# A change to a kernel

A Trainium2 kernel in raw Bass. Each change is traced through the code before it is run; then its result is given, and at the end why.

## The inputs

From the reference program:

~~~python
D_MODEL = 1024
BATCH = 1
SEQ = 512
DEPTH = 1
CHUNK = 64
Q_BLOCK = 128
D_MIX = D_MODEL
N_DIFF_HEADS = 4
DIFF_HEAD_DIM = 64
DIFF_V_DIM = 2 * DIFF_HEAD_DIM
D_ATTN = N_DIFF_HEADS * DIFF_V_DIM
D_RNN = D_MIX - D_ATTN
N_RNN_BLOCKS = 8
RNN_BLOCK = D_RNN // N_RNN_BLOCKS
CONV_WIDTH = 4
RG_C = 8.0
ROPE_THETA = 500000.0
ROPE_DIM = DIFF_HEAD_DIM // 4
D_FF = 2816
D_IN_PROJ = 3 * D_ATTN + 2 * D_RNN
EPS = 1e-6
NEG_INF = -1e30
kernel_name = "hybrid_diffattn_rglru_macaron"
_drawn_inputs = setup_inputs
def setup_inputs(seed: int = 0) -> dict:
    key = jax.random.key(seed)
    ks = jax.random.split(key, 26)
    f32 = jnp.float32
    def nrm(k, shape, scale):
        return jax.random.normal(k, shape, f32) * scale
    def gain(k, shape):
        return 1.0 + 0.05 * jax.random.normal(k, shape, f32)
    x = jax.random.normal(ks[0], (BATCH, SEQ, D_MODEL), f32)
    start = jax.random.randint(ks[1], (BATCH, 1), 0, 8 * SEQ, dtype=jnp.int32)
    positions = start + jnp.arange(SEQ, dtype=jnp.int32)[None, :]
    a_init = jax.random.uniform(ks[21], (DEPTH, D_RNN), f32, 0.9, 0.999)
    return {
        "x": x,
        "positions": positions,
        "ffn1_norm": gain(ks[2], (DEPTH, D_MODEL)),
        "ffn1_w_in": nrm(ks[3], (DEPTH, D_MODEL, 2 * D_FF), D_MODEL ** -0.5),
        "ffn1_w_out": nrm(ks[4], (DEPTH, D_FF, D_MODEL), D_FF ** -0.5),
        "mix_norm": gain(ks[5], (DEPTH, D_MODEL)),
        "w_in_proj": nrm(ks[6], (DEPTH, D_MODEL, D_IN_PROJ), D_MODEL ** -0.5),
        "q_norm": gain(ks[7], (DEPTH, DIFF_HEAD_DIM)),
        "k_norm": gain(ks[8], (DEPTH, DIFF_HEAD_DIM)),
        "lambda_q1": nrm(ks[9], (DEPTH, DIFF_HEAD_DIM), 0.1),
        "lambda_k1": nrm(ks[10], (DEPTH, DIFF_HEAD_DIM), 0.1),
        "lambda_q2": nrm(ks[11], (DEPTH, DIFF_HEAD_DIM), 0.1),
        "lambda_k2": nrm(ks[12], (DEPTH, DIFF_HEAD_DIM), 0.1),
        "subln_norm": gain(ks[13], (DEPTH, DIFF_V_DIM)),
        "conv_w": nrm(ks[14], (DEPTH, CONV_WIDTH, D_RNN), CONV_WIDTH ** -0.5),
        "conv_b": nrm(ks[15], (DEPTH, D_RNN), 0.01),
        "rg_w_a": nrm(ks[16], (DEPTH, N_RNN_BLOCKS, RNN_BLOCK, RNN_BLOCK), RNN_BLOCK ** -0.5),
        "rg_b_a": nrm(ks[17], (DEPTH, D_RNN), 0.01),
        "rg_w_x": nrm(ks[18], (DEPTH, N_RNN_BLOCKS, RNN_BLOCK, RNN_BLOCK), RNN_BLOCK ** -0.5),
        "rg_b_x": nrm(ks[19], (DEPTH, D_RNN), 0.01),
        "rg_a_param": jnp.log(a_init) - jnp.log1p(-a_init),
        "w_out_proj": nrm(ks[20], (DEPTH, D_MIX, D_MODEL), D_MIX ** -0.5),
        "ffn2_norm": gain(ks[22], (DEPTH, D_MODEL)),
        "ffn2_w_in": nrm(ks[23], (DEPTH, D_MODEL, 2 * D_FF), D_MODEL ** -0.5),
        "ffn2_w_out": nrm(ks[24], (DEPTH, D_FF, D_MODEL), D_FF ** -0.5),
    }
def setup_inputs(seed=0):
    import zlib
    import numpy as np
    out = dict(_drawn_inputs(seed))
    spreads = {}
    factors = {'lambda_q1': 23.188,
     'lambda_k1': 37.001,
     'conv_b': 6.527,
     'rg_b_a': 64.0,
     'rg_b_x': 47.367,
     'ffn2_norm': 3.29,
     'lambda_q2': 8.0,
     'lambda_k2': 8.0}
    for name, (base, spread) in spreads.items():
        noise = np.random.default_rng([zlib.crc32(name.encode()), seed]).standard_normal(out[name].shape)
        drawn = base * np.exp(spread * noise) if base else spread * noise
        out[name] = __import__('jax').numpy.asarray(drawn.astype(out[name].dtype))
    for name, factor in factors.items():
        out[name] = (out[name] * factor).astype(out[name].dtype)
    return out
~~~

## The kernel

This version passes the check below. Parts that the changes do not touch are left out, as marked.

~~~python
import math
from contextlib import ExitStack
import numpy as np
import concourse.bass as bass
from concourse import mybir
F32 = mybir.dt.float32
F32R = mybir.dt.float32r
BF16 = mybir.dt.bfloat16
I32 = mybir.dt.int32
ALU = mybir.AluOpType
ACT = mybir.ActivationFunctionType
AX = mybir.AxisListType
# ... lines 13 to 17 left out
MAP_DIM = 64
# ... lines 19 to 29 left out
KT = D_MODEL // P
FT = D_FF // P
TT = SEQ // P
RT = D_RNN // P
HALF_FT = FT // 2
SLOT = KT * 2 * P
IN_COLS = KT * 2 * P
OUT_COLS = HALF_FT * P
MIX_COLS = 4 * SEQ
FFN_IN, FFN_OUT = FT, 2 * KT
C_IN1 = 0
C_OUT1 = C_IN1 + FFN_IN
C_RNN = C_OUT1 + FFN_OUT
C_QKV = C_RNN + RT
C_PROJ = C_QKV + 6
C_IN2 = C_PROJ + 4
C_OUT2 = C_IN2 + FFN_IN
# ... lines 47 to 53 left out
def two_pi_parts():
    rest, parts = 2 * math.pi, []
    for _ in range(4):
        e = math.floor(math.log2(rest))
        unit = 2.0 ** (e - 10)
        part = math.floor(rest / unit) * unit
        parts.append(part)
        rest -= part
    return parts
def build(nc, xT, pos, cols_in, rows_in, bd_in, w_in1, w_out1, w_rnn, w_qkv, w_proj, w_in2, w_out2, out):
    stack = ExitStack()
    with stack:
        def sb(name, shape, dt=F32):
            return stack.enter_context(nc.sbuf_tensor(name, shape, dt))
        def sem(name):
            return stack.enter_context(nc.semaphore(name))
# ... lines 70 to 90 left out
        x, h_hi, h_lo, raw, w_hi, w_lo = (region(name, [P, KT * SEQ], dt, tiles_at + n * KT * KB2) for n, (name, dt) in enumerate((
            ("x", F32), ("h_hi", F32R), ("h_lo", F32R), ("raw", F32), ("w_hi", F32R), ("w_lo", F32R))))
        assert 2 * SLOT == KT * SEQ
# ... lines 94 to 105 left out
        for name, size in (("gt", 4 * KB2), ("xc", 4 * KB2), ("ra", 4 * KB2), ("ib", 4 * KB2),
# ... lines 107 to 110 left out
            at += -(-size // 32) * 32
# ... lines 112 to 133 left out
        ya_lo = region("ya_lo", [P, HEADS * SEQ], F32R, places["kT"])
        bank = [stack.enter_context(nc.psum_tensor(f"bank{i}", [P, SEQ], F32)) for i in range(8)]
        SUM_BANK, COL_BANK = 4, 5
        GATE_BANKS = (4, 5)
        AT_BANK, O_BANK = 4, 5
        PROJECT_STEPS = (2, 4, 5, 6, 8, 9, 10, 12, 13, 14)
        x_landed = [sem(f"x_landed{i}") for i in range(KT)]
        params_landed = [sem("cols_landed"), sem("params_landed")]
        bd_landed = sem("bd_landed")
        quarter_landed = [sem(f"quarter_landed{q}") for q in range(3)]
        quarter_high, quarter_low = sem("quarter_high"), sem("quarter_low")
# ... lines 145 to 150 stand in the diff
        g_done = sem("g_done")
        g_scaled = sem("g_scaled")
        u_scaled = sem("u_scaled")
        silu_made = sem("silu_made")
        prod_made = sem("prod_made")
        act_high, act_low = sem("act_high"), sem("act_low")
        x_updated = sem("x_updated")
        sq_made, sq_added = sem("sq_made"), sem("sq_added")
        h_high, h_low = sem("h_high"), sem("h_low")
        sum_done, root_made, rstd_made = sem("sum_done"), sem("root_made"), sem("rstd_made")
        dve_step = sem("dve_step")
# ... lines 162 to 170 left out
        qk_root, qk_made = sem("qk_root"), sem("qk_made")
        v_done, v_made = sem("v_done"), sem("v_made")
        turned, turned_out = sem("turned"), sem("turned_out")
        s_done, negmax_made, exp_made, a_made = sem("s_done"), sem("negmax_made"), sem("exp_made"), sem("a_made")
        aT_done, aT_made, av_done, o_made = sem("aT_done"), sem("aT_made"), sem("av_done"), sem("o_made")
        o_root, o_scaled, oT_done = sem("o_root"), sem("o_scaled"), sem("oT_done")
        ya_high, ya_low = sem("ya_high"), sem("ya_low")
        p_done, p_added = sem("p_done"), sem("p_added")
        stored = sem("stored")
        def tile(t, k, n=SEQ):
# ... lines 181 to 186 stand in the diff
            else:
                eng.wait_ge(chunk_used, USED(C_QKV + 2 * s + 1))
        EARLY_SQUARES = 3
        UNITS = [(h, qb) for h in range(HEADS) for qb in range(TT)]
        block = stack.enter_context(nc.Block())
        @block.sync
        def _(sp):
            sp.dma_start(cols[:, :], cols_in).then_inc(params_landed[0], 16)
            def load_x(i):
# ... lines 196 to 202 stand in the diff
                part = slice(q * IN_COLS // 4, (q + 1) * IN_COLS // 4)
                sp.dma_start(raw[:, part], w_in1[0:P, part]).then_inc(quarter_landed[q] if q < 3 else raw_landed[0], 16)
                load_x(2 * q + 1)
            load(w_in1, 1, 1, 1, IN_COLS, first=True)
            sp.dma_start(small[:, 0:TT].bitcast(I32), pos).then_inc(params_landed[1], 16)
            sp.dma_start(rows[:, :], rows_in).then_inc(params_landed[1], 16)
            with sp.Fori(1, FFN_IN // 2) as i:
                for s in range(2):
                    load(w_in1, i * 2 + s, i * 2 + (C_IN1 + s), s, IN_COLS)
            for w, count, c0, size in ((w_out1, FFN_OUT, C_OUT1, OUT_COLS), (w_rnn, RT, C_RNN, IN_COLS),
                                       (w_qkv, 6, C_QKV, MIX_COLS), (w_proj, 4, C_PROJ, MIX_COLS),
                                       (w_in2, FFN_IN, C_IN2, IN_COLS), (w_out2, FFN_OUT, C_OUT2, OUT_COLS)):
                with sp.Fori(0, count // 2) as i:
                    for s in range(2):
                        load(w, i * 2 + s, i * 2 + (c0 + s), s, size)
            for k in range(KT):
                sp.wait_ge(x_updated, 2 + 2 * KT + k + 1)
                sp.dma_start(out[k], tile(x, k)).then_inc(stored, 16)
            sp.wait_ge(stored, 16 * KT)
        @block.gpsimd
        def _(pool):
            pool.sem_inc(chunk_used, 2)
            pool.sem_inc(u_scaled, 2)
            pool.sem_inc(x_updated, 2)
            pool.memset(eps[:, :], EPS).then_inc(consts_made, 1)
            pool.memset(ones[:, :], 1.0).then_inc(consts_made, 1)
            freq = np.float32(ROPE_THETA) ** (-np.arange(0, 2 * ROPE_HALF, 2, dtype=np.float32) / np.float32(2 * ROPE_HALF))
            for j in range(ROPE_HALF):
                pool.memset(small[:, 8 + j:9 + j], float(freq[j])).then_inc(consts_made, 1)
            pool.memset(sq_sum[:, :], 0.0).then_inc(consts_made, 1)
            pool.memset(ident[:, :], 0.0).then_inc(pool_step, 1)
# ... lines 234 to 239 stand in the diff
                pool.memset(xrp[:, t * XP:t * XP + CONV - 1], 0.0).then_inc(consts_made, 1)
            pool.memset(mask[:, :], 0.0).then_inc(pool_step, 1)
            pool.wait_ge(pool_step, 2)
# ... lines 243 to 248 stand in the diff
        def _(act):
            tables = [0]
            def bring_table(func):
                act.activation(spare[:, tables[0]:tables[0] + 1], eps[:, :], func)
                tables[0] += 1
# ... lines 254 to 261 stand in the diff
            def square(k, s):
                act.activation(sq[:, s * SEQ:(s + 1) * SEQ], tile(x, k), ACT.Square).then_inc(sq_made, 1)
            def root(n):
                act.wait_ge(sum_done, n)
                act.activation(rstd[:, :], bank[SUM_BANK][:, :], ACT.Sqrt, scale=1.0 / D_MODEL,
                               bias=eps[:, :]).then_inc(root_made, 1)
            def ffn_in_step(f, n, s, size_next):
                if size_next:
                    highs(n + (C_IN1, C_IN2)[f] + 1, 1 - s, size_next)
                act.wait_ge(g_scaled, n + (FT * f + 1))
                part = slice(s * SEQ, (s + 1) * SEQ)
                act.activation(gate_s[f][:, part], gate_s[f][:, part], ACT.Silu).then_inc(silu_made, 1)
                act.wait_ge(prod_made, n + (FT * f + 1))
                act.activation(tile(act_hi[f], n), up_s[f][:, part], ACT.Copy).then_inc(act_high, 1)
            def ffn_out_pair(f, i, sizes):
                for j in range(4):
                    if sizes[j]:
                        highs(i * 4 + ((C_OUT1, C_OUT2)[f] + j + 1), 1 - j % 2, sizes[j])
# ... lines 280 to 285 left out
            def ffn(f, size_next):
                c0 = (C_IN1, C_IN2)[f]
                def squares(first, last):
                    for k in range(first, last):
# ... lines 290 to 294 left out
                highs(c0 + 1, 1, IN_COLS)
# ... lines 296 to 298 left out
                highs(c0 + 2, 0, IN_COLS)
# ... lines 300 to 302 left out
                with act.Fori(1, FFN_IN // 2 - 1) as i:
                    ffn_in_step(f, i * 2, 0, IN_COLS)
                    ffn_in_step(f, i * 2 + 1, 1, IN_COLS)
                ffn_in_step(f, FFN_IN - 2, 0, IN_COLS)
                ffn_in_step(f, FFN_IN - 1, 1, OUT_COLS)
# ... lines 308 to 311 left out
                with act.Fori(0, KT // 2 - 1) as i:
                    ffn_out_pair(f, i, [OUT_COLS] * 4)
                if f == 0:
# ... lines 315 to 317 left out
                    act.activation(small[:, 8:8 + RT], small[:, 4:4 + RT], ACT.Exp, scale=-1.0).then_inc(sp_exp, 1)
                ffn_out_pair(f, KT // 2 - 1, [OUT_COLS] * 3 + [size_next])
            act.wait_ge(consts_made, 1)
            bring_table(ACT.Copy)
            act.wait_ge(params_landed[0], 16)
            for k in range(KT):
                act.wait_ge(x_landed[k], 16)
                gained(k, COL_G1)
                if k % 2 == 0:
                    q = k // 2
                    act.wait_ge(quarter_landed[q] if q < 3 else raw_landed[0], 16)
                    part = slice(q * IN_COLS // 4, (q + 1) * IN_COLS // 4)
                    act.activation(w_hi[:, part], raw[:, part], ACT.Copy).then_inc((quarter_high, high_made)[q % 2], 1)
            ffn(0, MIX_COLS)
            highs(C_RNN + 1, 1, IN_COLS)
            root(2)
            def sigmoids(t):
# ... lines 335 to 340 left out
                act.activation(tile(th, t), tile(ra, t), ACT.Tanh, scale=decay[:, t:t + 1]).then_inc(tanh_made, 1)
                act.activation(tile(ra, t), tile(ra, t), ACT.Exp, scale=decay[:, RT + t:RT + t + 1]).then_inc(tanh_made, 1)
# ... lines 343 to 350 left out
            def y_highs(t):
                act.wait_ge(yr_made, t + 1)
                act.activation(tile(yr_hi, t), tile(ib, t), ACT.Copy).then_inc(yr_high, 1)
            highs(C_RNN + 2, 0, IN_COLS)
            highs(C_RNN + 3, 1, IN_COLS)
            sigmoids(0)
            highs(C_QKV, 0, MIX_COLS)
            sigmoids(1)
            highs(C_QKV + 1, 1, MIX_COLS)
            sigmoids(2)
            highs(C_QKV + 2, 0, MIX_COLS)
            sigmoids(3)
            def qk_squares(s):
                for t in range(TT):
# ... lines 365 to 368 left out
                    act.activation(sq[:, (n % 2) * SEQ:(n % 2 + 1) * SEQ], bank[4 * s + t][:, :], ACT.Square,
                                   scale=small[:, 16 + t:17 + t]).then_inc(qk_sq, 1)
            def qk_root_of(s):
                act.wait_ge(qk_scaled, (s + 1) * TT)
                act.activation(st[:, s * 32:s * 32 + 32], st[:, s * 32:s * 32 + 32], ACT.Sqrt, scale=1.0 / MAP_DIM,
                               bias=eps[:, :]).then_inc(qk_root, 1)
            def turned_heads(dst, s):
                for h in range(0, HEADS, 2):
                    act.wait_ge(turned, s * HEADS + h + 1)
                    act.activation(tile(dst, h), bank[4 + h][:, :], ACT.Copy).then_inc(turned_out, 1)
            act.wait_ge(col_made, 1)
            qk_squares(0)
            highs(C_QKV + 3, 1, MIX_COLS)
            qk_root_of(0)
            roots()
            highs(C_QKV + 4, 0, MIX_COLS)
            gelus()
            qk_squares(1)
            highs(C_QKV + 5, 1, MIX_COLS)
            qk_root_of(1)
            bring_table(ACT.Exp)
            highs(C_PROJ, 0, MIX_COLS)
            turned_heads(qT, 0)
            def take_v(t):
                tile_done(act, v_done, 2, t)
                act.activation(tile(v, t), bank[t][:, :], ACT.Copy, scale=small[:, 16 + t:17 + t]).then_inc(v_made, 1)
# ... lines 395 to 399 left out
            def leave(u):
# ... lines 401 to 405 left out
                act.activation(o[:, qb * D_ATTN + h * V_DIM:qb * D_ATTN + (h + 1) * V_DIM], b[:, 0:P],
                               ACT.Copy).then_inc(o_made, 1)
            def take_aT(u):
# ... lines 409 to 412 left out
                act.activation(aT[:, (u % 2) * SEQ:(u % 2) * SEQ + width], bank[AT_BANK][:, 0:width],
                               ACT.Copy).then_inc(aT_made, 1)
            for u, (h, qb) in enumerate(UNITS):
                width = (qb + 1) * P
                act.wait_ge(negmax_made, u + 1)
                for m in range(2):
# ... lines 419 to 421 left out
                    act.activation(probs[:, at:at + width], bank[(u % 2) * 2 + m][:, 0:width], ACT.Exp,
                                   scale=MAP_DIM ** -0.5, bias=small[:, 32 + 2 * (u % 2) + m:33 + 2 * (u % 2) + m],
# ... lines 424 to 431 left out
                if u == RT:
                    highs(C_PROJ + 1, 1, MIX_COLS)
# ... lines 434 to 438 left out
            act.activation(st[:, 64:80], st[:, 64:80], ACT.Sqrt, scale=1.0 / V_DIM, bias=eps_o[:, :]).then_inc(o_root, 1)
            highs(C_PROJ + 2, 0, MIX_COLS)
            for h in range(HEADS):
                act.wait_ge(oT_done, h + 1)
                act.activation(tile(ya_hi, h), bank[h][:, :], ACT.Copy, scale=sub_gain[:, :]).then_inc(ya_high, 1)
            highs(C_PROJ + 3, 1, MIX_COLS)
            for k in range(KT):
                if k == 4:
                    highs(C_PROJ + 4, 0, IN_COLS)
                act.wait_ge(x_updated, 2 + KT + k + 1)
                gained(k, COL_G2)
                if k >= 2:
                    act.wait_ge(sq_added, 2 * KT + k - 1)
                square(k, k % 2)
            ffn(1, 0)
        @block.vector
        def _(dve):
            links = [0]
            def link(ins):
# ... lines 458 to 468 stand in the diff
                    dve.wait_ge(sq_added, n)
                dve.tensor_tensor(sq_sum[:, :], sq_sum[:, :], sq[:, s * SEQ:(s + 1) * SEQ], ALU.add).then_inc(sq_added, 1)
            def gained(k, n, gain_col):
                dve.wait_ge(h_high, n + 1)
                dve.scalar_tensor_tensor(tile(h_lo, k), tile(x, k), cols[:, bass.ds(k + gain_col, 1)],
                                         tile(h_hi, k).bitcast(F32), ALU.mult, ALU.subtract).then_inc(h_low, 1)
            def reciprocal_root(n):
                dve.wait_ge(root_made, n)
                dve.reciprocal(rstd[:, :], rstd[:, :]).then_inc(rstd_made, 1)
                dve.memset(sq_sum[:, :], 0.0).then_inc(dve_step, 1)
                links[0] += 1
                dve.wait_ge(rstd_made, n)
# ... lines 481 to 488 stand in the diff
                dve.wait_ge(g_done, one)
                dve.tensor_tensor(gate_s[f][:, part], bank[2 * s][:, :], rstd[:, :], ALU.mult).then_inc(g_scaled, 1)
                dve.wait_ge(chunk_used, n + USED((C_IN1, C_IN2)[f]))
                dve.scalar_tensor_tensor(up_s[f][:, part], bank[2 * s + 1][:, :], 0.5, rstd[:, :],
                                         ALU.mult, ALU.mult).then_inc(u_scaled, 1)
                dve.wait_ge(u_scaled, one + 2)
                dve.wait_ge(silu_made, one)
                dve.tensor_tensor(up_s[f][:, part], up_s[f][:, part], gate_s[f][:, part], ALU.mult).then_inc(prod_made, 1)
                dve.wait_ge(act_high, one)
                dve.tensor_tensor(tile(act_lo[f], n), up_s[f][:, part], tile(act_hi[f], n).bitcast(F32),
# ... lines 499 to 506 stand in the diff
                        s = j // 2
                        k = i * 2 + s
                        dve.wait_ge(chunk_used, i * 4 + USED((C_OUT1, C_OUT2)[f] + j))
                        dve.tensor_tensor(tile(x, k), bank[4 + s][:, :], tile(x, k), ALU.add).then_inc(x_updated, 1)
                        if f == 0:
                            gained(k, k + KT, COL_GM)
                            add_square(k + KT, s)
            def angles():
                dve.wait_ge(params_landed[1], 32)
                pos_f, turns = small[:, 32:32 + TT], small[:, 64:64 + TT * ROPE_HALF]
# ... lines 517 to 523 left out
                link(dve.tensor_scalar(turns, angle, 1.0 / (2 * math.pi), ROUND, ALU.mult, ALU.add))
                link(dve.tensor_scalar(turns, turns, -ROUND, None, ALU.add))
                link(dve.tensor_scalar(turns_hi, turns, ROUND * 2.0 ** 11, None, ALU.add))
                link(dve.tensor_scalar(turns_hi, turns_hi, -ROUND * 2.0 ** 11, None, ALU.add))
                link(dve.tensor_tensor(turns, turns, turns_hi, ALU.subtract))
                for part in two_pi_parts():
                    for n in (turns_hi, turns):
                        link(dve.scalar_tensor_tensor(angle, n, -part, angle, ALU.mult, ALU.add))
                link(dve.tensor_scalar(sin[:, :], angle, 3.1415925, -3.1415925, ALU.min, ALU.max))
                dve.tensor_scalar(cos[:, :], sin[:, :], 0.5, None, ALU.mult).then_inc(ang_made, 1)
            def rotation_and_dots():
                dve.wait_ge(sin_made, 2)
                link(dve.tensor_tensor(cos[:, :], cos[:, :], cos[:, :], ALU.mult))
                link(dve.tensor_scalar(cos[:, :], cos[:, :], -2.0, 1.0, ALU.mult, ALU.add))
                for j, (p, q) in enumerate(((ROW_LQ1, ROW_LK1), (ROW_LQ2, ROW_LK2))):
                    link(dve.tensor_tensor(rows[:, bass.ts(p, MAP_DIM)], rows[:, bass.ts(p, MAP_DIM)],
                                           rows[:, bass.ts(q, MAP_DIM)], ALU.mult))
                    link(dve.tensor_reduce(small[:, j:j + 1], rows[:, bass.ts(p, MAP_DIM)], AX.X, ALU.add))
# ... lines 542 to 546 left out
            def lambda_factors():
                dve.wait_ge(lam_exps, 1)
                link(dve.tensor_tensor(small[:, 0:1], small[:, 2:3], small[:, 3:4], ALU.subtract))
                neg_lam, inv_c = small[:, 1:2], map_gain[:, 0:1]
                link(dve.tensor_scalar(neg_lam, small[:, 0:1], LAMBDA_INIT, -1.0, ALU.add, ALU.mult))
# ... lines 552 to 557 left out
            def channel_decay():
                dve.wait_ge(sp_exp, 1)
                e, s1, s2, acc = (small[:, c:c + RT] for c in (8, 12, 24, 28))
                link(dve.tensor_scalar(s1, e, 2.0, None, ALU.add))
                link(dve.reciprocal(s1, s1))
                link(dve.tensor_tensor(s1, s1, e, ALU.mult))
                link(dve.tensor_tensor(s2, s1, s1, ALU.mult))
                TERMS = 8
                link(dve.tensor_scalar(acc, s2, 1.0 / (2 * TERMS + 1), 1.0 / (2 * TERMS - 1), ALU.mult, ALU.add))
                for n in range(TERMS - 2, -1, -1):
                    link(dve.tensor_tensor(acc, acc, s2, ALU.mult))
                    link(dve.tensor_scalar(acc, acc, 1.0 / (2 * n + 1), None, ALU.add))
                link(dve.tensor_tensor(acc, acc, s1, ALU.mult))
                link(dve.scalar_tensor_tensor(acc, acc, 2.0, small[:, 20:20 + RT], ALU.mult, ALU.add))
                link(dve.tensor_scalar(decay[:, 0:RT], acc, RG_C, None, ALU.mult))
                dve.tensor_scalar(decay[:, RT:2 * RT], acc, -RG_C, None, ALU.mult).then_inc(decay_made, 1)
# ... lines 574 to 583 stand in the diff
                with dve.Fori(1, FFN_IN // 2 - 1) as i:
                    ffn_in_step(f, i * 2, 0, IN_COLS)
                    ffn_in_step(f, i * 2 + 1, 1, IN_COLS)
                ffn_in_step(f, FFN_IN - 2, 0, IN_COLS, angles if f == 0 else None)
                ffn_in_step(f, FFN_IN - 1, 1, OUT_COLS)
                ffn_out_pair(f, 0, [OUT_COLS] * 4, {2: rotation_and_dots} if f == 0 else None)
                with dve.Fori(1, KT // 2 - 1) as i:
                    ffn_out_pair(f, i, [OUT_COLS] * 4)
                ffn_out_pair(f, KT // 2 - 1, [OUT_COLS] * 3 + [size_next],
                             {0: lambda_factors, 2: channel_decay} if f == 0 else None)
            dve.wait_ge(params_landed[0], 16)
            dve.wait_ge(consts_made, CONSTS_FIRST)
            for k in range(KT):
                gained(k, k, COL_G1)
                if k % 2 == 0:
                    q = k // 2
                    dve.wait_ge((quarter_high, high_made)[q % 2], q // 2 + 1)
                    part = slice(q * IN_COLS // 4, (q + 1) * IN_COLS // 4)
# ... lines 602 to 608 stand in the diff
                if t >= 2:
                    dve.wait_ge(xc_made, t - 1)
                at = t % 2 * XP
                dve.tensor_tensor(xrp[:, at + CONV - 1:at + XP], bank[6 * (t % 2)][:, :], rstd[:, :],
                                  ALU.mult).then_inc(xr_taken, 1)
            def take_gate(t):
                dve.wait_ge(chunk_used, USED(C_RNN + t))
                dve.tensor_tensor(tile(gt, t), bank[6 * (t % 2) + 1][:, :], rstd[:, :], ALU.mult).then_inc(gate_taken, 1)
            def convolve(t):
                dve.wait_ge(xr_taken, t + 1)
                xr_at = t % 2 * XP
                tap = lambda j: cols[:, COL_CONV + j * RT + t:COL_CONV + j * RT + t + 1]
                link(dve.tensor_scalar(tile(xc, t), xrp[:, xr_at + 3:xr_at + 3 + SEQ], tap(3),
                                       cols[:, COL_CB + t:COL_CB + t + 1], ALU.mult, ALU.add))
                for j in (2, 1):
                    link(dve.scalar_tensor_tensor(tile(xc, t), xrp[:, xr_at + j:xr_at + j + SEQ], tap(j), tile(xc, t),
                                                  ALU.mult, ALU.add))
                dve.scalar_tensor_tensor(tile(xc, t), xrp[:, xr_at:xr_at + SEQ], tap(0), tile(xc, t),
                                         ALU.mult, ALU.add).then_inc(xc_made, 1)
            def variance(t):
# ... lines 629 to 637 left out
                dve.scalar_tensor_tensor(tile(th, t), a2, 1.0, tile(th, t), ALU.add, ALU.mult).then_inc(var_made, 1)
            def scan(t):
                dve.wait_ge(mult_made, t + 1)
                link(dve.tensor_tensor(tile(ib, t), tile(ib, t), tile(th, t), ALU.mult))
                link(dve.tensor_tensor_scan(tile(xc, t), tile(ra, t), tile(ib, t), 0.0, ALU.mult, ALU.add))
                dve.wait_ge(gelu_made, t + 1)
                dve.tensor_tensor(tile(ib, t), tile(xc, t), tile(gt, t), ALU.mult).then_inc(yr_made, 1)
            def y_lows(t):
                dve.wait_ge(yr_high, t + 1)
                dve.tensor_tensor(tile(yr_lo, t), tile(ib, t), tile(yr_hi, t).bitcast(F32), ALU.subtract).then_inc(yr_low, 1)
            dve.wait_ge(consts_made, CONSTS_ALL)
            for t in range(RT):
                take_xr(t)
                if t == 1:
                    dve.wait_ge(col_done, 1)
# ... lines 653 to 663 stand in the diff
                gain = rows[:, bass.ts(row, MAP_DIM)].unsqueeze(1).to_broadcast([P, MAPS, MAP_DIM])
                for t in range(TT):
                    n = s * TT + t
                    dve.wait_ge(qk_sq, n + 1)
                    dve.tensor_reduce(st[:, s * 32 + t * MAPS:s * 32 + (t + 1) * MAPS],
                                      sq[:, (n % 2) * SEQ:(n % 2 + 1) * SEQ].rearrange("p (m d) -> p m d", m=MAPS),
                                      AX.X, ALU.add).then_inc(dve_step, 1)
                    links[0] += 1
                    dve.scalar_tensor_tensor(tile(dst, t).rearrange("p (m d) -> p m d", m=MAPS),
                                             bank[4 * s + t][:, :].rearrange("p (m d) -> p m d", m=MAPS),
                                             small[:, 16 + t:17 + t], gain, ALU.mult, ALU.mult).then_inc(qk_scaled, 1)
                dve.wait_ge(dve_step, links[0])
            def rotate(s, dst):
# ... lines 677 to 688 left out
                dve.tensor_tensor(x1, tmp[0], tmp[1], ALU.subtract).then_inc(dve_step, 1)
                links[0] += 1
                link(dve.tensor_tensor(x2, tmp[2], tmp[3], ALU.add))
                dve.wait_ge(qk_root, s + 1)
                factor = st[:, s * 32:s * 32 + 32]
                link(dve.reciprocal(factor, factor))
                flat = dst[:, :].rearrange("p (m d) -> p m d", m=TT * MAPS)
                dve.tensor_tensor(flat, flat, factor.unsqueeze(2).to_broadcast([P, TT * MAPS, MAP_DIM]),
                                  ALU.mult).then_inc(qk_made, 1)
            def turned_heads(dst, s):
                for h in range(1, HEADS, 2):
# ... lines 700 to 715 stand in the diff
            def projected(j):
                if j % 4 < 3:
                    dve.wait_ge(p_done, j // 4 * 3 + j % 4 + 1)
                else:
                    dve.wait_ge(chunk_used, USED(C_PROJ + j // 4))
                dve.tensor_tensor(tile(x, j), bank[6 + j % 2][:, :], tile(x, j), ALU.add).then_inc(p_added, 1)
            def maxima(u):
                h, qb = UNITS[u]
                width = (qb + 1) * P
                dve.wait_ge(s_done, u + 1)
# ... lines 726 to 733 left out
            def combine(u):
# ... lines 735 to 747 left out
                p0, p1 = (probs[:, ((u % 2) * 2 + m) * SEQ:((u % 2) * 2 + m) * SEQ + width] for m in range(2))
                link(dve.tensor_scalar(a_u, p0, small[:, r:r + 1], None, ALU.mult))
                dve.scalar_tensor_tensor(a_u, p1, small[:, r + 1:r + 2], a_u, ALU.mult, ALU.add).then_inc(a_made, 1)
            N = len(UNITS)
            maxima(0)
            maxima(1)
            for u in range(N):
                combine(u)
                if u + 2 < N:
                    maxima(u + 2)
# ... lines 758 to 765 stand in the diff
            dve.wait_ge(o_root, 1)
            factor = st[:, 64:80]
            link(dve.reciprocal(factor, factor))
            for h in range(HEADS):
                o_h = o[:, :].rearrange("p (t h d) -> p t h d", t=TT, h=HEADS)[:, :, h, :]
                factor_h = factor.rearrange("p (t h) -> p t h", t=TT)[:, :, h:h + 1]
                dve.tensor_tensor(o_h, o_h, factor_h.to_broadcast([P, TT, V_DIM]), ALU.mult).then_inc(o_scaled, 1)
# ... lines 773 to 790 stand in the diff
                    dve.wait_ge(chunk_used, USED(C_PROJ + 2 + k // 4))
                dve.wait_ge(p_added, k + 1)
                dve.tensor_tensor(tile(x, k), bank[k][:, :], tile(x, k), ALU.add).then_inc(x_updated, 1)
                gained(k, 2 * KT + k, COL_G2)
                add_square(2 * KT + k, k % 2)
            ffn(1, 0)
        @block.tensor
        def _(pe):
            def product(dst, stat, mov, first, last):
                (s_hi, s_lo), (m_hi, m_lo) = stat, mov
                pe.matmul(dst, s_hi, m_hi, start=first, stop=False)
                pe.matmul(dst, s_hi, m_lo, start=False, stop=False)
                return pe.matmul(dst, s_lo, m_hi, start=False, stop=last)
# ... lines 804 to 809 stand in the diff
                pe.wait_ge(sq_added, n * KT)
                pe.wait_ge(consts_made, CONSTS_FIRST)
                pe.matmul(bank[SUM_BANK][:, :], ones[:, :], sq_sum[:, :], start=True, stop=True).then_inc(sum_done, 1)
            def in_tile(s, g, dst, done, ks=range(KT)):
                for k in ks:
                    mm = product(dst, weights(s, (2 * k + g) * P), parts(h_hi, h_lo, k * SEQ), k == 0, k == KT - 1)
                    if k == KT - 1:
                        mm.then_inc(done, 1)
            def ffn(f):
                c0 = (C_IN1, C_IN2)[f]
                def first_step():
# ... lines 821 to 828 stand in the diff
                        for g in range(2):
                            mm = product(bank[g][:, :], weights(0, (2 * k + g) * P), parts(h_hi, h_lo, k * SEQ),
                                         k == 0, k == KT - 1)
# ... lines 832 to 838 stand in the diff
                        meanwhile()
                        in_tile(s, 0, bank[2 * s][:, :], g_done, range(KT - 2, KT))
                    else:
                        in_tile(s, 0, bank[2 * s][:, :], g_done)
                    in_tile(s, 1, bank[2 * s + 1][:, :], chunk_used)
                first_step()
                if f == 0:
                    in_step(0, 1, lambda: sum_squares(1))
                else:
                    sum_squares(3)
                    in_step(0, 1)
                with pe.Fori(1, FFN_IN // 2) as i:
                    in_step(i, 0)
                    in_step(i, 1)
# ... lines 853 to 859 stand in the diff
                        for k in range(HALF_FT):
                            kk = half * HALF_FT + k
                            mm = product(bank[4 + s][:, :], weights(half, k * P),
                                         parts(act_hi[f], act_lo[f], kk * SEQ), kk == 0, kk == FT - 1)
                        mm.then_inc(chunk_used, 1)
            pe.wait_ge(consts_made, CONSTS_FIRST)
            for _ in range(12):
                pe.matmul(bank[SUM_BANK][:, 0:P], ones[:, :], ones[:, :], start=True, stop=True)
            ffn(0)
            def columns_of_rstd():
                pe.wait_ge(rstd_made, 2)
                for t in range(TT):
                    mm = pe.transpose(bank[COL_BANK][:, bass.ts(t, P)], rstd[:, bass.ts(t, P)], ident[:, :])
# ... lines 873 to 879 stand in the diff
                    for kk in range(KT // 2):
                        k = half * (KT // 2) + kk
                        mm = product(bank[first_bank + t][:, :], parts(h_hi, h_lo, k * SEQ + t * P, P),
                                     weights(half, kk * SEQ, SEQ), k == 0, k == KT - 1)
                    if t == TT - 1:
                        mm.then_inc(chunk_used, 1)
                    elif half:
                        mm.then_inc(done, 1)
            def turn(src, s):
                pe.wait_ge(qk_made, s + 1)
                if s == 0:
                    pe.wait_ge(qk_scaled, 2 * TT)
                else:
                    pe.wait_ge(turned_out, HEADS)
                for h in range(HEADS):
                    for t in range(TT):
                        mm = pe.transpose(bank[4 + h][:, bass.ts(t, P)], src[:, t * D_ATTN + h * P:t * D_ATTN + (h + 1) * P],
                                          ident[:, :])
# ... lines 898 to 904 stand in the diff
                    if t == 0 and gate == 0:
                        pe.wait_ge(h_low, KT + k + 1)
                    mm = product(bank[6 * (t % 2) + gate][:, :], weights(t % 2, (2 * k + gate) * P),
                                 parts(h_hi, h_lo, k * SEQ), k == 0, k == KT - 1)
                mm.then_inc((xr_done, chunk_used)[gate], 1)
            def rnn_gates(t):
                pe.wait_ge(xc_made, t + 1)
                if t == 0:
                    pe.wait_ge(bd_landed, 16)
                    pe.wait_ge(col_made, 1)
# ... lines 915 to 941 left out
            def scores(u):
# ... lines 943 to 945 left out
                for m in range(2):
                    rows_m = slice(m * MAP_DIM, (m + 1) * MAP_DIM)
# ... lines 948 to 962 left out
            def values(u):
                h, qb = UNITS[u]
                pe.wait_ge(aT_made, u + 1)
                if u >= 1:
                    pe.wait_ge(o_made, u)
                for kt in range(qb + 1):
                    mm = pe.matmul(bank[O_BANK][:, 0:P], aT[:, (u % 2) * SEQ + kt * P:(u % 2) * SEQ + (kt + 1) * P],
                                   v[:, kt * D_ATTN + h * V_DIM:kt * D_ATTN + (h + 1) * V_DIM], start=kt == 0, stop=kt == qb)
                mm.then_inc(av_done, 1)
            def project(j, kks=range(4)):
# ... lines 973 to 979 stand in the diff
                    pe.wait_ge(p_added, j - 1)
                dst = bank[6 + j % 2] if j < KT else bank[j - KT]
                for kk in kks:
                    mm = product(dst[:, :], weights(q % 2, kk * SEQ + jj * P), parts(hi, lo, kk * SEQ), kk == 0, kk == 3)
                if kks[-1] == 3:
                    mm.then_inc(p_done if jj < 3 else chunk_used, 1)
            N = len(UNITS)
            pe.wait_ge(turned_out, 2 * HEADS)
            pe.wait_ge(v_made, 2)
            pe.wait_ge(consts_made, CONSTS_ALL)
# ... lines 990 to 1019 left out
def kernel(**inputs):
# ... lines 1021 to 1028 left out
    def ffn_in(w):
        return w.reshape(KT, P, 2, FT, P).transpose(3, 1, 0, 2, 4).reshape(FT * P, IN_COLS)
    def ffn_out(w):
        return w.reshape(2, HALF_FT, P, KT, P).transpose(3, 0, 2, 1, 4).reshape(2 * KT * P, OUT_COLS)
# ... lines 1033 to 1043 left out
    arrays = {
# ... lines 1045 to 1051 left out
        "w_rnn": w_in[:, :, 3 * D_ATTN:].reshape(KT, P, 2, RT, P).transpose(3, 1, 0, 2, 4).reshape(RT * P, IN_COLS),
        "w_qkv": w_in[:, :, :3 * D_ATTN].reshape(2, 4, P, 3, SEQ).transpose(3, 0, 2, 1, 4).reshape(6 * P, MIX_COLS),
        "w_proj": branch_last.transpose(0, 3, 2, 1, 4).reshape(4 * P, MIX_COLS),
# ... lines 1055 to 1064 left out
~~~

## The check

Each version is built for the chip and then run in the instruction-level simulator with its race detector on. The run must end, and the outputs must be finite and agree with the reference within bounds. A version can fail by a data race, a semaphore race, a deadlock, NaN or inf, wrong values, a read of memory that it has not written, or a refusal by the build. The simulator fills memory that was never written with NaN and refuses most reads of bytes that still belong to an earlier tile.

## Change 1, to the kernel above

~~~diff
--- before.py
+++ after.py
@@ -145,6 +145,8 @@
         raw_landed = [sem("raw_landed0"), sem("raw_landed1")]
         high_made = sem("high_made")
         low_made = sem("low_made")
+        minus_made = sem("minus_made")
+        low_landed = [sem("low_landed0"), sem("low_landed1")]
         chunk_used = sem("chunk_used")
         consts_made = sem("consts_made")
         pool_step = sem("pool_step")
@@ -181,6 +183,8 @@
             return t[:, bass.ds(k * n, n)]
         def USED(c):
             return c + 3
+        def LANDED(c, slot):
+            return c * 16 + 16 * slot
         def tile_done(eng, done, s, t):
             if t < TT - 1:
                 eng.wait_ge(done, (s * (TT - 1) if s < 2 else 0) + t + 1)
@@ -196,7 +200,8 @@
                 sp.dma_start(tile(x, i), xT[i]).then_inc(x_landed[i], 16)
             def load(w, n, c, slot, size, first=False):
                 if not first:
-                    sp.wait_ge(low_made, c * 2 - 2)
+                    sp.wait_ge(high_made, c * 2 - 2)
+                    sp.wait_ge(low_landed[slot], LANDED(c - 2, slot))
                 sp.dma_start(raw[:, slot * SLOT:slot * SLOT + size], w[bass.ds(n * P, P), :]).then_inc(raw_landed[slot], 16)
             for q in range(4):
                 load_x(2 * q)
@@ -234,6 +239,14 @@
             pool.wait_ge(pool_step, 1)
             pool.affine_select(out=ident[:, :], in_=ident[:, :], compare_op=ALU.not_equal, fill=1.0, base=0,
                                pattern=[[-1, P]], channel_multiplier=1).then_inc(consts_made, 1)
+            def lows(first, last):
+                for c in range(first, last):
+                    slot, size = c % 2, OUT_COLS if C_OUT1 <= c < C_RNN or c >= C_OUT2 else IN_COLS
+                    for j in range(2):
+                        part = slice(slot * SLOT + j * size // 2, slot * SLOT + (j + 1) * size // 2)
+                        pool.wait_ge(minus_made, 2 * (c - 1) + j + 1)
+                        pool.dma_start(w_lo[:, part].bitcast(F32), raw[:, part], accum_op=ALU.add).then_inc(low_landed[slot], 16)
+            lows(1, C_RNN + 1)
             pool.wait_ge(chunk_used, USED(C_RNN - 1))
             pool.dma_start(bd[:, :], bd_in).then_inc(bd_landed, 16)
             for t in range(2):
@@ -243,6 +256,7 @@
             for r in (0, MAP_DIM):
                 pool.memset(mask[r:r + 1, 0:64], 1.0).then_inc(consts_made, 1)
                 pool.memset(mask[r:r + 1, P:P + 64], NEG_INF).then_inc(consts_made, 1)
+            lows(C_RNN + 1, C_OUT2 + FFN_OUT)
         CONSTS_FIRST = 2 + ROPE_HALF + 2
         CONSTS_ALL = CONSTS_FIRST + 2 + 4
         @block.scalar
@@ -254,8 +268,10 @@
             def highs(c, slot, size):
                 act.wait_ge(raw_landed[slot], (c - slot) * 8 + 16)
                 act.wait_ge(chunk_used, c + 1)
-                for j in range(2):
-                    part = slice(slot * SLOT + j * size // 2, slot * SLOT + (j + 1) * size // 2)
+                halves = [slice(slot * SLOT + j * size // 2, slot * SLOT + (j + 1) * size // 2) for j in range(2)]
+                for part in halves:
+                    act.activation(w_lo[:, part], raw[:, part], ACT.Copy, scale=-1.0).then_inc(minus_made, 1)
+                for part in halves:
                     act.activation(w_hi[:, part], raw[:, part], ACT.Copy).then_inc(high_made, 1)
             def gained(k, gain_col):
                 act.activation(tile(h_hi, k), tile(x, k), ACT.Copy, scale=cols[:, bass.ds(k + gain_col, 1)]).then_inc(h_high, 1)
@@ -458,11 +474,6 @@
                 links[0] += 1
                 ins.then_inc(dve_step, 1)
                 dve.wait_ge(dve_step, links[0])
-            def lows(c, slot, size):
-                for j in range(2):
-                    part = slice(slot * SLOT + j * size // 2, slot * SLOT + (j + 1) * size // 2)
-                    dve.wait_ge(high_made, c * 2 + (j + 1))
-                    dve.tensor_tensor(w_lo[:, part], raw[:, part], w_hi[:, part].bitcast(F32), ALU.subtract).then_inc(low_made, 1)
             def add_square(n, s):
                 dve.wait_ge(sq_made, n + 1)
                 if not (isinstance(n, int) and n == 0):
@@ -481,8 +492,6 @@
                 dve.wait_ge(dve_step, links[0])
             def ffn_in_step(f, n, s, size_next, meanwhile=None):
                 part = slice(s * SEQ, (s + 1) * SEQ)
-                if size_next:
-                    lows(n + (C_IN1, C_IN2)[f] + 1, 1 - s, size_next)
                 if meanwhile:
                     meanwhile()
                 one = n + (FT * f + 1)
@@ -499,8 +508,6 @@
                                   ALU.subtract).then_inc(act_low, 1)
             def ffn_out_pair(f, i, sizes, meanwhile=None):
                 for j in range(4):
-                    if sizes[j]:
-                        lows(i * 4 + ((C_OUT1, C_OUT2)[f] + j + 1), 1 - j % 2, sizes[j])
                     if meanwhile and j in meanwhile:
                         meanwhile[j]()
                     if j % 2:
@@ -574,10 +581,8 @@
             def ffn(f, size_next):
                 for k in range(EARLY_SQUARES if f == 0 else 0):
                     add_square(k, k % 2)
-                lows((C_IN1, C_IN2)[f] + 1, 1, IN_COLS)
                 for k in range(EARLY_SQUARES, KT if f == 0 else 0):
                     add_square(k, k % 2)
-                lows((C_IN1, C_IN2)[f] + 2, 0, IN_COLS)
                 reciprocal_root((1, 3)[f])
                 ffn_in_step(f, 0, 0, 0)
                 ffn_in_step(f, 1, 1, 0)
@@ -602,7 +607,6 @@
                     dve.tensor_tensor(w_lo[:, part], raw[:, part], w_hi[:, part].bitcast(F32),
                                       ALU.subtract).then_inc((quarter_low, low_made)[q % 2], 1)
             ffn(0, MIX_COLS)
-            lows(C_RNN + 1, 1, IN_COLS)
             reciprocal_root(2)
             def take_xr(t):
                 dve.wait_ge(xr_done, t + 1)
@@ -653,11 +657,9 @@
                     dve.tensor_copy(small[:, 16:16 + TT],
                                     bank[COL_BANK][:, :].rearrange("p (t c) -> p t c", t=TT)[:, :, 0]).then_inc(col_made, 1)
                 take_gate(t)
-                lows(C_RNN + t + 2, t % 2, IN_COLS if t < 2 else MIX_COLS)
                 convolve(t)
                 if t >= 1:
                     variance(t - 1)
-            lows(C_QKV + 2, 0, MIX_COLS)
             variance(RT - 1)
             dve.wait_ge(col_made, 1)
             def qk_scale(s, dst, row):
@@ -700,16 +702,12 @@
                     dve.wait_ge(turned, s * HEADS + h + 1)
                     dve.tensor_copy(tile(dst, h), bank[4 + h][:, :]).then_inc(turned_out, 1)
             qk_scale(0, qn, ROW_QG)
-            lows(C_QKV + 3, 1, MIX_COLS)
             rotate(0, qn)
-            lows(C_QKV + 4, 0, MIX_COLS)
             scan(0)
             scan(1)
             qk_scale(1, kn, ROW_KG)
-            lows(C_QKV + 5, 1, MIX_COLS)
             rotate(1, kn)
             turned_heads(qT, 0)
-            lows(C_PROJ, 0, MIX_COLS)
             scan(2)
             turned_heads(kT, 1)
             scan(3)
@@ -758,8 +756,6 @@
                 if u < RT // 2:
                     y_lows(2 * u)
                     y_lows(2 * u + 1)
-                if u == RT:
-                    lows(C_PROJ + 1, 1, MIX_COLS)
                 if u - 1 in PROJECT_STEPS and PROJECT_STEPS.index(u - 1) % 2:
                     projected(PROJECT_STEPS.index(u - 1) // 2)
             done = len([n for n in PROJECT_STEPS[1::2] if n < N - 1])
@@ -773,18 +769,13 @@
             lows_at, heads_at = KT // 2 + 1, KT - 2
             for j in range(done, heads_at):
                 projected(j)
-                if j == lows_at:
-                    lows(C_PROJ + 2, 0, MIX_COLS)
             for h in range(HEADS):
                 dve.wait_ge(ya_high, h + 1)
                 dve.scalar_tensor_tensor(tile(ya_lo, h), bank[h][:, :], sub_gain[:, :], tile(ya_hi, h).bitcast(F32),
                                          ALU.mult, ALU.subtract).then_inc(ya_low, 1)
             for j in range(heads_at, KT):
                 projected(j)
-            lows(C_PROJ + 3, 1, MIX_COLS)
             for k in range(KT):
-                if k == KT // 2:
-                    lows(C_PROJ + 4, 0, IN_COLS)
                 if k % 4 < 3:
                     dve.wait_ge(p_done, (2 + k // 4) * 3 + k % 4 + 1)
                 else:
@@ -804,6 +795,9 @@
             def weights(slot, col, n=P):
                 at = slot * SLOT + col
                 return w_hi[:, at:at + n], w_lo[:, at:at + n]
+            def split_done(c, slot):
+                pe.wait_ge(high_made, c * 2 + 2)
+                pe.wait_ge(low_landed[slot], LANDED(c, slot))
             def parts(hi, lo, at, n=SEQ):
                 return hi[:, at:at + n], lo[:, at:at + n]
             def sum_squares(n):
@@ -821,8 +815,8 @@
                     for k in range(KT):
                         if f == 0 and k % 2 == 0:
                             pe.wait_ge((quarter_low, low_made)[k // 2 % 2], k // 4 + 1)
-                        if f == 1 and k % (KT // 2) == 0:
-                            pe.wait_ge(low_made, 2 * c0 + 1 + k // (KT // 2))
+                        if f == 1 and k == 0:
+                            split_done(c0, 0)
                         if k == 0:
                             pe.wait_ge(u_scaled, FT * f + 1)
                         pe.wait_ge(h_low, 2 * KT * f + k + 1)
@@ -832,7 +826,7 @@
                             if k == KT - 1:
                                 mm.then_inc((g_done, chunk_used)[g], 1)
                 def in_step(i, s, meanwhile=None):
-                    pe.wait_ge(low_made, i * 4 + 2 * ((C_IN1, C_IN2)[f] + s + 1))
+                    split_done(i * 2 + ((C_IN1, C_IN2)[f] + s), s)
                     pe.wait_ge(u_scaled, i * 2 + (FT * f + s + 1))
                     if meanwhile:
                         in_tile(s, 0, bank[2 * s][:, :], g_done, range(KT - 2))
@@ -853,7 +847,7 @@
                 with pe.Fori(0, KT // 2) as i:
                     for j in range(4):
                         s, half = j // 2, j % 2
-                        pe.wait_ge(low_made, i * 8 + 2 * ((C_OUT1, C_OUT2)[f] + j + 1))
+                        split_done(i * 4 + ((C_OUT1, C_OUT2)[f] + j), half)
                         if half == 0:
                             pe.wait_ge(x_updated, i * 2 + (2 * KT * f + s + 1))
                         pe.wait_ge(act_low, FT * f + (half + 1) * HALF_FT)
@@ -873,7 +867,7 @@
                 mm.then_inc(col_done, 1)
             def token_chunk(s, half, first_bank, done, meanwhile=None):
                 c = C_QKV + 2 * s + half
-                pe.wait_ge(low_made, 2 * (c + 1))
+                split_done(c, half)
                 for t in range(TT):
                     if t == TT // 2 and meanwhile:
                         meanwhile()
@@ -898,7 +892,7 @@
                     mm.then_inc(turned, 1)
             def recurrent(t, gate):
                 if gate == 0:
-                    pe.wait_ge(low_made, 2 * (C_RNN + t + 1))
+                    split_done(C_RNN + t, t % 2)
                     if t >= 2:
                         pe.wait_ge(gate_taken, t - 1)
                 for k in range(KT):
@@ -973,7 +967,7 @@
                 q, jj = j // 4, j % 4
                 hi, lo = (yr_hi, yr_lo) if j < KT else (ya_hi, ya_lo)
                 if jj == 0:
-                    pe.wait_ge(low_made, 2 * (C_PROJ + q + 1))
+                    split_done(C_PROJ + q, q % 2)
                 if j == 0:
                     pe.wait_ge(yr_low, kks[-1] + 1)
                 if 2 <= j < KT and kks[0] == 0:
~~~

### Trace

1. Hunks in diff order.
- Semaphores `minus_made` and `low_landed[0..1]` are added. `LANDED(c, slot) = c*16 + 16*slot` is added.
- `load` on SP waits on `high_made` and `low_landed[slot]` in place of `low_made`; it writes `raw`.
- Pool gains `lows`: two accumulating DMAs per chunk, `raw` into `w_lo`, called for chunks 1..38 and then for the rest.
- ACT `highs` first writes `w_lo = -raw` twice (`minus_made`), then `w_hi` twice (`high_made`).
- DVE loses `lows` and all its calls. The chunk 0 quarter subtraction at its start stays.
- PE gains `split_done(c, slot)`, used wherever `low_made` was waited on, except for the first step of FFN 1.

2. `LANDED` counts. Each chunk makes two DMAs of 16, so 32 per chunk on its slot. In slot 1, chunk 1 ends at 32 and `LANDED(1,1)` = 16+16 = 32; chunk 3 gives 64 against 48+16 = 64. Slot 0 has no accumulate for chunk 0, because `lows(1, ...)` starts at 1; chunk 2 ends at 32 and `LANDED(2,0)` = 32. The last chunk is C_OUT2+15: C_OUT1=22, C_RNN=38, C_QKV=42, C_PROJ=48, C_IN2=52, C_OUT2=74, so chunk 89 in slot 1. That slot's 45 chunks give 1440, and `LANDED(89,1)` = 1424+16 = 1440. The counts agree.

3. Do two DMAs in flight on one semaphore let a wait pass early? The Trainium skill's DMA page warns that only the full count shows that data landed. The waits ask for the sum of both halves. Chunk c+2 adds to the same slot only after its `minus_made`, and ACT makes that after `chunk_used >= c+3`, which follows PE's wait on chunk c. Nothing later can fill in for a missing half, so the count is full.

4. `minus_made`. Pool waits for `2*(c-1)+j+1`: chunk 1 needs 1 and 2, chunk 2 needs 3 and 4, chunk 89 needs 177 and 178. `highs` runs once per chunk in order from 1, with two increments each. The values meet.

5. Arithmetic and legality. ACT writes `w_lo` as F32R with scale -1, so the tile holds the negative of the rounded value, and adding `raw` gives `raw - w_hi`. The destination is bitcast to F32 and the source is F32, so nothing is cast. The DMA page puts accumulation on the GpSimd queue, which is where this DMA is. Its row on accumulating DMAs asks that earlier accesses to the same bytes be complete: the ACT write is waited on through `minus_made`, and the two halves are disjoint. PE reads only after `split_done`.

6. ACT's overwrite of `w_lo`. `act.wait_ge(chunk_used, c + 1)`: the count begins at 2 and chunk n leaves n+3, so c+1 means chunk c-2 has been used. For chunk 2 the count is 3, so chunk 0 is used and its quarter values in `w_lo` are no longer needed. This closes.

7. Pool order and deadlock. `lows(1, 39)` ends with chunk 38, then Pool waits for `USED(37)` = 40. Chunk 37 can finish with chunks up to 38 split; ACT has `highs(C_RNN)` as `size_next` at the end of FFN 0 and needs only used counts. `bd` is then loaded, and `lows(39, 90)` follows. `recurrent(0)` needs chunk 38 only, and the later constants wait on nothing from chunk 39. No cycle appears in the printed lines.

8. Who still reads `raw` when SP reloads it? For chunk c >= 3 the readers of chunk c-2 are ACT (minus and high) and Pool's DMAs. `high_made >= 2c-2`: chunk c-2 leaves `2(c-2)+2` = 2c-2, so all four ACT reads are finished, and `low_landed[slot] >= LANDED(c-2, slot)` covers the DMA reads. Chunk 3: `high_made >= 4`, `low_landed[1] >= 32`. This is sound.

9. The first trip, chunk 2 in slot 0. `with sp.Fori(1, FFN_IN // 2)` at i=1, s=0 calls `load(w_in1, 2, 2, 0, IN_COLS)`. It waits for `high_made >= 2` and `low_landed[0] >= LANDED(0,0)` = 0, which is met at once. Chunk 0 has other readers: the quarter loop on DVE, `dve.tensor_tensor(w_lo[:, part], raw[:, part], w_hi[:, part].bitcast(F32), ALU.subtract).then_inc((quarter_low, low_made)[q % 2], 1)`. It reads `raw` columns 0 to IN_COLS, which is slot 0.

10. Does anything else order that DVE read before the reload? ACT increments `high_made` for q=1 and q=3 as its copies complete, so the count reaches 2 when quarter 3's copy to `w_hi` ends. DVE's quarter 3 begins with `dve.wait_ge((quarter_high, high_made)[q % 2], q // 2 + 1)`, that is `high_made >= 2`: the very same event. The SP DMA and the DVE subtraction are released together. Quarter 2's subtraction, on `quarter_high`, can also still be pending, since DVE must first wait for h_high and run `gained`.

11. Is SP held by another wait? Before this load it issues the quarters, x tiles, chunk 1 with `first=True`, pos and rows; none of them waits. `load` has no `chunk_used` or `low_made` wait now. The replaced `low_made >= 2` counted DVE's quarters 1 and 3, and through DVE's order quarter 2 as well. `low_made` survives for PE only, and PE does not gate this load. The write of `raw[:, 0:IN_COLS]` therefore has no order with DVE's read of quarter 3.

12. Other places. `project`, `token_chunk`, `recurrent` and `ffn_out_pair` use the right slots: `q % 2`, `half`, `t % 2`, `half`, with chunk parities matching since each base is even. In the first step of FFN 2, `split_done(52, 0)` waits for `high_made >= 106` and `low_landed[0] >= 832`; slot 0 has chunks 2..52, 26 of them, so 832 is exact.

13. Forecast. The steady-state handover closes, but chunk 0's split stays on DVE and never counts on `low_landed`, so the first reload of slot 0 has lost its order with DVE's reads of `raw`. The missing order exists on every schedule, whichever access comes first in time. A detector that tracks happens-before order should report it as a data race before any value matters.

Verdict before the run: it fails with a data race (chance of passing: 4 in 100).

### Result

The version failed with a data race.

~~~text
RaceCondition: Single-core race (core 0)
WRITE(raw_52) without proper synchronization with prior op READ(raw_52) which is DVE instruction #2, but this WRITE is only synchronized with DVE instructions through #0. The current op is SDMA packets on HWDGE queue of SP (qSPDynamicHW) engines 0,1,2,3,4,5,6,7,8,9,10,11,12,13,14,15 (#16 on engine 0).
Prior Instruction I-1701 : DVE TensorTensor wait:S[quarter_high]>=1 out=[dt.float32r@w_lo_54_set:[[4096, 128], [1, 512]]] in=[dt.float32@raw_52_set:[[4096, 128], [1, 512]], dt.float32@w_hi_53_set:[[4096, 128], [1, 512]]] op=AluOpType.subtract  update:S[quarter_low]++1
Current Instruction I-127 :  SP DMACopy out=[dt.float32@raw_52_set:[[4096, 128], [1, 2048]], R64[SP_bcreg0_lo:SP_bcreg0_hi]] in=[dt.float32@w_in1_dram_set:R[SP_tmp_125][[2048, 128], [1, 2048]], R64[SP_bcreg0_lo:SP_bcreg0_hi]] queue=qSPDynamicHW mode=Copy oob_is_err=True cce_op=AluOpType.bypass single_packet=False ant_dge_precooked=True  update:S[raw_landed0]+=16
~~~

## Trying a fix

Steps 9 to 11 found it: I-127 is chunk 2's load; I-1701, on `quarter_high` >= 1, is quarter 0's subtraction. SP needs `low_made` >= 2. The removed waits also gave PE DVE's order before `token_chunk` reuses banks 0, 1, 6, 7 and `project(14)`, `project(15)` banks 6, 7.

~~~diff
--- before.py
+++ after.py
@@ -212,4 +212,5 @@
             sp.dma_start(small[:, 0:TT].bitcast(I32), pos).then_inc(params_landed[1], 16)
             sp.dma_start(rows[:, :], rows_in).then_inc(params_landed[1], 16)
+            sp.wait_ge(low_made, 2)
             with sp.Fori(1, FFN_IN // 2) as i:
                 for s in range(2):
@@ -869,4 +870,6 @@
                 c = C_QKV + 2 * s + half
                 split_done(c, half)
+                if half == 0 and s < 2:
+                    pe.wait_ge(gate_taken, RT - 1 + s)
                 for t in range(TT):
                     if t == TT // 2 and meanwhile:
@@ -973,4 +976,6 @@
                 if 2 <= j < KT and kks[0] == 0:
                     pe.wait_ge(p_added, j - 1)
+                if j >= 2 * KT - 2:
+                    pe.wait_ge(p_added, j - KT + 1)
                 dst = bank[6 + j % 2] if j < KT else bank[j - KT]
                 for kk in kks:
~~~

`low_made` now ends at 2, after DVE's quarters 1 and 3; program order brings in quarters 0 and 2, so the reload follows all four reads. The PE waits ask for `gate_taken` 3 and 4 and `p_added` 7 and 8, all reached before the removed `lows` calls, so no new cycle should arise. The remaining risk is an order that left-out lines also drew from `low_made`, or a numerical surprise from the accumulating DMA. Chance of passing: 72 in 100.

The patched version passed the check.

The run confirms that `sp.wait_ge(low_made, 2)` cures the race while the accumulating DMAs stay; the patched version was not run on a chip. It gives up a reload of slot 0 before DVE's chunk 0 subtractions end. The calls of `token_chunk` and `project` are left out, so the need of the `gate_taken` and `p_added` waits is a guess, not proven.

## Why change 1 failed

A reload must be ordered after every reader of the bytes that it overwrites. The Trainium skill's architecture page calls unsynced concurrent access to one memory a real hazard. Before the change, `low_made` >= 2 protected `raw` slot 0: it counted DVE's quarters 1 and 3, and DVE's order covered 0 and 2. A late DVE read on a chip would take chunk 2's weights for chunk 0's; not run.

The trace in hindsight. The forecast was right, and steps 9 to 11 decided it. The trace worked on quarters 2 and 3, while the message shows quarter 0, whose read is equally unordered. Step 12 misnames a place: the `split_done` with `half` outside `token_chunk` stands in PE's `ffn`, not in `ffn_out_pair`. Step 7 says that ACT's `highs(C_RNN)` needs only used counts; it also waits for `raw_landed`, and so for SP's load of chunk 38. Recounted: chunk 89 needs 1440 on `low_landed[1]`, `split_done(52, 0)` needs 106 and 832, and chunk c-2 leaves 2c-2 on `high_made`. The patched version, which adds waits and takes none away, settles for this check the doubts on the accumulating DMAs, Pool's order and deadlock.

To carry over. When the wait that guards a buffer's reload moves to other semaphores, list every reader of the bytes, those left on the old engine and the first-trip special case included, and check that the reload is still ordered after each.
